# A change to a kernel

A Trainium2 kernel in Tile. Each change is traced through the code before it is run; then its result is given, and at the end why.

## The inputs

From the reference program:

~~~python
D_MODEL = 1024
BATCH = 1
SEQ = 1024
DEPTH = 1
GRID_W = 64
CTX_LEN = 256
ATT_HEADS = 16
ATT_KV_HEADS = 4
ATT_HEAD_DIM = 64
ATT_GROUP = ATT_HEADS // ATT_KV_HEADS
WINDOW = 128
ATT_BLOCK = 128
ROPE_BASE = 10000.0
ATT_SCALE = ATT_HEAD_DIM ** -0.5
ML_HEADS = 4
ML_QK_DIM = 128
ML_V_DIM = 256
ML_CHUNK = 128
D_FF = 2816
CONV_W = 3
EPS = 1e-6
NEG_INF = -1e30
ATT_Q_W = ATT_HEADS * ATT_HEAD_DIM
ATT_KV_W = ATT_KV_HEADS * ATT_HEAD_DIM
ML_QK_W = ML_HEADS * ML_QK_DIM
ML_V_W = ML_HEADS * ML_V_DIM
ML_GATE_W = 2 * 2 * ML_HEADS
IN_SPLITS = (ATT_Q_W, ATT_KV_W, ATT_KV_W, ML_QK_W, ML_QK_W, ML_V_W, ML_V_W, ML_GATE_W, D_MODEL, D_MODEL)
IN_W = ATT_Q_W + 2 * ATT_KV_W + 2 * ML_QK_W + 2 * ML_V_W + ML_GATE_W + 2 * D_MODEL
kernel_name = "hybrid_mlstm_swa_dit_layer"
_drawn_inputs = setup_inputs
def setup_inputs(seed: int = 0) -> dict:
    key = jax.random.key(seed)
    ks = jax.random.split(key, 24)
    f32 = jnp.float32
    def nrm(k, shape, scale):
        return jax.random.normal(k, shape, f32) * scale
    gate_offset = jnp.array([0.0, 3.0], f32).reshape(1, 1, 2, 1)
    return {
        "x": nrm(ks[0], (BATCH, SEQ, D_MODEL), 1.0),
        "c": nrm(ks[1], (BATCH, D_MODEL), 1.0),
        "ctx": nrm(ks[2], (BATCH, CTX_LEN, D_MODEL), 1.0),
        "c_ctx": nrm(ks[3], (D_MODEL,), 1.0),
        "w_mod": nrm(ks[4], (DEPTH, D_MODEL, 6 * D_MODEL), 0.5 * D_MODEL ** -0.5),
        "b_mod": nrm(ks[5], (DEPTH, 6 * D_MODEL), 0.02),
        "norm1_w": 1.0 + nrm(ks[6], (DEPTH, D_MODEL), 0.02),
        "w_in": nrm(ks[7], (DEPTH, D_MODEL, IN_W), D_MODEL ** -0.5),
        "q_norm_w": 1.0 + nrm(ks[8], (DEPTH, ATT_HEAD_DIM), 0.02),
        "k_norm_w": 1.0 + nrm(ks[9], (DEPTH, ATT_HEAD_DIM), 0.02),
        "attn_sink": nrm(ks[10], (DEPTH, ATT_HEADS), 0.5),
        "ml_gate_b": gate_offset + nrm(ks[11], (DEPTH, 2, 2, ML_HEADS), 0.3),
        "ml_norm_w": 1.0 + nrm(ks[12], (DEPTH, ML_V_W), 0.02),
        "w_branch_att": nrm(ks[13], (DEPTH, ATT_Q_W, D_MODEL), ATT_Q_W ** -0.5),
        "w_branch_ml": nrm(ks[14], (DEPTH, ML_V_W, D_MODEL), ML_V_W ** -0.5),
        "w_out": nrm(ks[15], (DEPTH, D_MODEL, D_MODEL), D_MODEL ** -0.5),
        "norm2_w": 1.0 + nrm(ks[16], (DEPTH, D_MODEL), 0.02),
        "w_up": nrm(ks[17], (DEPTH, D_MODEL, 2 * D_FF), D_MODEL ** -0.5),
        "conv_w": nrm(ks[18], (DEPTH, CONV_W, 2 * D_FF), CONV_W ** -0.5),
        "conv_b": nrm(ks[19], (DEPTH, 2 * D_FF), 0.02),
        "w_down": nrm(ks[20], (DEPTH, D_FF, D_MODEL), D_FF ** -0.5),
    }
def setup_inputs(seed=0):
    import zlib
    import numpy as np
    out = dict(_drawn_inputs(seed))
    spreads = {}
    factors = {'ctx': 4.151,
     'b_mod': 2.872,
     'norm1_w': 8.0,
     'q_norm_w': 8.0,
     'k_norm_w': 8.0,
     'attn_sink': 8.0,
     'ml_norm_w': 33.067,
     'norm2_w': 8.0,
     'conv_b': 8.0}
    for name, (base, spread) in spreads.items():
        noise = np.random.default_rng([zlib.crc32(name.encode()), seed]).standard_normal(out[name].shape)
        drawn = base * np.exp(spread * noise) if base else spread * noise
        out[name] = jnp.asarray(drawn.astype(out[name].dtype))
    for name, factor in factors.items():
        out[name] = (out[name] * factor).astype(out[name].dtype)
    return out
~~~

## The kernel

This version passes the check below. Parts that the changes do not touch are left out, as marked.

~~~python
import math
from contextlib import ExitStack, nullcontext
import concourse.bass as bass
import concourse.tile as tile
from concourse import mybir
from concourse._compat import with_exitstack
F32 = mybir.dt.float32
F32R = mybir.dt.float32r
AF = mybir.ActivationFunctionType
ALU = mybir.AluOpType
AX = mybir.AxisListType
PSUM = bass.MemoryType.PSUM
# ... lines 13 to 16 left out
NCTX = 256
# ... lines 18 to 20 left out
NCB = NCTX // P
NBLK = NT // P
HD = 64
# ... lines 24 to 41 left out
class Weights:
# ... lines 43 to 50 left out
    def pair(self, src, n, block=None):
# ... lines 52 to 59 left out
        h, lo = self.halves(i, n)
# ... lines 61 to 63 left out
    def halves(self, i, n):
        h = self.hp.tile([P, 2, self.W], F32R, tag="h", name=f"{self.name}h{i}")[:, :, :n]
        lo = self.lp.tile([P, 2, self.W], F32R, tag="l", name=f"{self.name}l{i}")[:, :, :n]
        return h, lo
# ... lines 68 to 85 left out
def layer_kernel(ctx: ExitStack, tc: tile.TileContext, A: dict, out: bass.AP, dbg=None):
# ... lines 87 to 124 left out
    kx_d = dr.tile([NCB, P, MLH * DQK], F32, name="kx_d")
    vx_d = dr.tile([NCB, P, MLH * DV], F32, name="vx_d")
# ... lines 127 to 133 left out
    with ExitStack() as st:
        at = attention_setup(E, st)
        stage_startup(E, at)
# ... lines 137 to 140 left out
        if dbg.get("stop") != "hT":
            stage_attention(E, st, at)
# ... lines 143 to 201 left out
def attention_setup(E, st):
    nc, tc, A = E.nc, E.tc, E.A
    ap = st.enter_context(tc.tile_pool(name="at1", bufs=1, reuse_waits="tile"))
    at = Ctx()
# ... lines 206 to 233 left out
    Vc = ap.tile([P, NCB, NKV, P], F32R, name="Vc")
    at.__dict__.update(maskA=maskA, mask7=mask7, nsink=nsink, sink=sink, qw=qw, TA=TA, TB=TB, KcA=KcA, KcB=KcB, Vc=Vc, constants=constants, tables=tables)
    return at
def stage_startup(E, at):
# ... lines 238 to 240 left out
    with ExitStack() as st:
# ... lines 242 to 258 left out
        def load(i):
            t = block(f"x{i}")
            src = A["ctx"][i * P : (i + 1) * P] if i < NCB else A["x"][(i - NCB) * P : (i - NCB + 1) * P]
            nc.sync.dma_start(t, src)
            return t
        def norm(i, t, late=None):
            junk = wp.tile([P, D], F32, tag="junk", name=f"xj{i}", bufs=1)
            with ExitStack() as pin:
                if late is not None:
                    pin.enter_context(tc.issue_after(late.ins))
                if i >= NCB + 3:
# ... lines 270 to 300 left out
        def turn_context(k2):
            pt = tp_tile(f"xct{k2}")
            for j in range(2):
                for c in range(NCB):
# ... lines 305 to 313 left out
        for i in range(2):
# ... lines 315 to 323 left out
            if i == 0:
                modulation(0)
                for c in range(NCB):
# ... lines 327 to 329 left out
        at.constants()
# ... lines 331 to 347 left out
        def both(ps, w, n, ks):
            for k in ks:
                for c in range(NCB):
# ... lines 351 to 360 left out
        def latents(n):
            for _ in range(min(n, len(pieces))):
                t, k = pieces.pop(0)
                if k == 0:
                    for c in range(4):
                        norm(NCB + 4 * t + c, X[4 * t + c], wts.last if t == 0 and c >= 2 else None)
                latent(t, k)
        pkc = [mm_tile(f"pkc{c}") for c in range(NCB)]
        both(pkc, wkc, 256, range(0, KT, 2))
        kc = [wp.tile([P, 256], F32, tag="kc", name=f"kc{c}", bufs=2) for c in range(NCB)]
        for c in range(NCB):
# ... lines 372 to 374 left out
        for c in range(4):
            X[c] = load(NCB + c)
        ps2 = s_tile("pvc")
        pvc = [ps2[:, c * 512 : (c + 1) * 512] for c in range(NCB)]
        both(pvc, wvc, 256, range(0, KT, 2))
        def context_values(prior):
            for c in range(NCB):
                pv = pvc[c][:, :256].rearrange("p (h d) -> p h d", d=HD)
                with tc.issue_after(prior[0].ins):
                    copy_act(nc, at.Vc[:, c, :, 0:HD], pv)
                with tc.issue_after(prior[1].ins):
                    nc.vector.tensor_tensor(at.Vc[:, c, :, HD:P], pv, at.Vc[:, c, :, 0:HD].bitcast(F32), op=ALU.subtract)
        def context_keys():
            for c in range(NCB):
# ... lines 389 to 401 left out
                nc.vector.tensor_tensor(kv4, kv4, at.qw[:, 1, None, :].to_broadcast([P, NKV, HD]), op=ALU.mult)
                kk, kl = k_stack(kf, NKV, f"c{c}")
                for src, dst in ((kk, at.KcA), (kl, at.KcB)):
# ... lines 405 to 409 left out
        for i in range(4):
            if i % 2:
                ps2 = s_tile(f"cx{i}")
                pcx = [ps2[:, c * 512 : (c + 1) * 512] for c in range(NCB)]
            else:
                pcx = [mm_tile(f"cx{i}_{c}") for c in range(NCB)]
            w = []
            for k in range(0, KT, 2):
# ... lines 418 to 425 left out
                if i == 1 and k < 4:
                    for c in range(2 * k, 2 * k + 4, 2):
                        X[4 + c // 2] = load(NCB + 4 + c // 2)
            if i == 2:
                at.tables(cs)
            if i == 0:
                context_keys()
            for c in range(NCB):
# ... lines 434 to 445 left out
def stage_attention(E, st, at):
    nc, tc, A, ident, expo, hT, wts, vecT = E.nc, E.tc, E.A, E.ident, E.expo, E.hT, E.wts, E.vecT
    mm_tile, tp_tile, s_tile, attT_d = E.mm_tile, E.tp_tile, E.s_tile, E.attT_d
    maskA, mask7, nsink, sink, TA, TB = at.maskA, at.mask7, at.nsink, at.sink, at.TA, at.TB
    KcA, KcB, Vc = at.KcA, at.KcB, at.Vc
# ... lines 451 to 457 left out
    def proj(g, b):
# ... lines 459 to 469 left out
        if g == 0:
            nc.vector.tensor_tensor(E.gtile[:, NCB + b], ps[:, 384:400], E.gb, op=ALU.add)
# ... lines 472 to 495 left out
    def stacks(g, b):
# ... lines 497 to 507 left out
        halves = slice(0, HD), slice(HD, P)
        for r in range(2):
            hi, lo = halves[r], halves[1 - r]
# ... lines 511 to 513 left out
        for r in range(2):
            hi, lo = halves[r], halves[1 - r]
# ... lines 516 to 555 left out
    def pv(g, b):
        n = f"{g}_{b}"
        Ps, b0, b1 = S3.pop((g, b))
        nk = b1 - b0 + NCB
        po = mm_tile(f"po{n}")
        parts = []
        def values(kb, prior=None):
            ph, plo = parts[kb]
# ... lines 564 to 567 left out
        for kb in range(nk):
# ... lines 569 to 574 left out
            parts.append((ph, plo))
# ... lines 576 to 632 left out
    done = 0
    mod_load(E, dp, 0)
    for n in range(N + 5):
        if n % 2 and done < 48:
            mod_product(E, dp, done, 48)
            done += 1
        if n < N:
            proj(*seq[n])
        if 0 <= n - 1 < N:
            stacks(*seq[n - 1])
        if n not in SKIPS and n < N + len(SKIPS):
            filler(n - sum(s < n for s in SKIPS))
        if 0 <= n - 3 < N:
            scores(*seq[n - 3])
        if 0 <= n - 4 < N:
            pv(*seq[n - 4])
        filled()
        if done < 48:
            mod_product(E, dp, done, 48)
            done += 1
def stage_mlstm(E, st):
    nc, tc, A, ident, expo, hT, wts, dr = E.nc, E.tc, E.A, E.ident, E.expo, E.hT, E.wts, E.dr
    mm_tile, tp_tile, s_tile, mlT_d, gtile = E.mm_tile, E.tp_tile, E.s_tile, E.mlT_d, E.gtile
    E.psx_s.close()
    psd = E.psx_s.enter_context(tc.tile_pool(name="ps_d", bufs=2, space=PSUM, reuse_waits="tile"))
    E.d_tile = lambda name: psd.tile([P, 512], F32, tag="d", name=name)
    mp = st.enter_context(tc.tile_pool(name="ml1", bufs=1, reuse_waits="tile"))
    kp = st.enter_context(tc.tile_pool(name="mlk", bufs=13, reuse_waits="tile"))
    vp = st.enter_context(tc.tile_pool(name="mlv", bufs=13, reuse_waits="tile"))
    mlw = mp.tile([P, 2 * MLH], F32, name="mlw")
    nc.sync.dma_start(mlw, A["ml_norm_w"])
    mlmask = mp.tile([P, 2, P], F32, name="mlmask")
    nc.sync.dma_start(mlmask, A["mlmask"])
    ones2 = mp.tile([P, 4], F32, name="ones2")
    nc.gpsimd.memset(ones2, 0.0)
    nc.gpsimd.memset(ones2[:, 0:1], 1.0)
    zz = mp.tile([P, P], F32, name="zz")
    nc.gpsimd.memset(zz, 0.0)
    ones = mp.tile([P, P], F32, name="onesm")
    nc.gpsimd.memset(ones, 1.0)
    def b512(name):
        return bp.tile([P, 512], F32R, tag="b512", name=name)
    H = {}
    def orders(h):
        f = list(range(NBLK))
        bk = [1, 0] + list(range(NBLK - 1, NCB - 1, -1))
        return [(0, f), (1, bk)] if h % 2 == 0 else [(1, bk), (0, f)]
    def v_tiles(h, j, src):
        vh = vp.tile([P, DVA], F32R, tag="VH", name=f"VH{h}_{j}")
        vl = vp.tile([P, DVA], F32R, tag="VL", name=f"VL{h}_{j}")
        nc.gpsimd.tensor_copy(vh[:, DV:DVA], ones2[:, 0:2])
        nc.gpsimd.tensor_copy(vl[:, DV:DVA], ones2[:, 2:4])
        split_from(nc, vh[:, 0:DV], vl[:, 0:DV], src)
        return vh, vl
    def load_kv(h):
        src, w = A["w_ml"][h], []
        for k2 in range(KT // 2):
            if h == 0 or k2 < KT // 2 - 1:
                hi, lo = wts.pair(src[:, 2 * k2 : 2 * k2 + 2, :], 384)
            else:
                hi, lo = wts.halves(f"kv{h}", 384)
                for j in range(2):
                    raw = bp.tile([P, 512], F32, tag="b512", name=f"wr{h}_{j}")[:, :384]
                    nc.sync.dma_start(raw, src[:, 2 * k2 + j, :])
                    E.wkv = split_from(nc, hi[:, j], lo[:, j], raw, both=True)
            w += [(hi[:, j], lo[:, j]) for j in range(2)]
        H.setdefault(h, {})["wkv"] = w
    def proj_kv(h):
        w = H[h].pop("wkv")
        ks, vs = [None] * NBLK, [None] * NBLK
        for j in orders(h)[0][1]:
            k = kp.tile([P, DQK], F32, tag="k", name=f"k{h}_{j}")
            if j < NCB:
                nc.sync.dma_start(k, E.kx_d[j][:, h * DQK : (h + 1) * DQK])
                vr = kp.tile([P, DV], F32, tag="vr", name=f"vr{h}_{j}", bufs=2)
                nc.sync.dma_start(vr, E.vx_d[j][:, h * DV : (h + 1) * DV])
                vs[j] = v_tiles(h, j, vr)
            else:
                ps = mm_tile(f"kv{h}_{j}")
                mm3(nc, ps[:, :384], hT, w, sl((j - NCB) * P, P), sl(0, 384))
# ... lines 713 to 718 stand in the diff
                branch_sums()
        H.setdefault(h, {}).update(k=ks, V=vs)
    def proj_q(h):
        w = wts.load(A["w_mlqo"][h], 384)
        H.setdefault(h, {})["wqo"] = w
        qT = []
        for t in range(2):
            ps = mm_tile(f"q{h}_{t}")
            mm3(nc, ps, w, hT, sl(0, DQK), sl(t * 512, 512))
            qh, ql = b512(f"qh{h}_{t}"), b512(f"ql{h}_{t}")
            split_from(nc, qh, ql, ps)
            qT.append((qh, ql))
        H[h]["qT"] = qT
    def trans_k(h):
        kT = []
        for t in range(2):
            pt = tp_tile(f"kT{h}_{t}")
            for c in range(4):
                nc.tensor.transpose(pt[:, c * P : (c + 1) * P], H[h]["k"][NCB + 4 * t + c], ident)
            kh, kl = b512(f"kh{h}_{t}"), b512(f"kl{h}_{t}")
            split_from(nc, kh, kl, pt)
            kT.append((kh, kl))
        H[h]["kT"] = kT
    def halves(h):
        return (1, 0) if h % 2 == 0 else (0, 1)
    def proj_o(h):
        w = H[h]["wqo"]
        sgs = [rp.tile([P, 2, 512], F32, tag="sg", name=f"sg{h}_{t}", bufs=2) for t in range(2)]
        for t in halves(h):
            for v in range(2):
                ps = mm_tile(f"mo{h}_{t}_{v}")
                mm3(nc, ps, w, hT, sl(DQK + v * P, P), sl(t * 512, 512))
                fn = AF.Sigmoid if h == MLH - 1 else AF.Copy
                nc.scalar.activation(sgs[t][:, v], ps, fn)
        H[h]["sg"] = sgs
    GC = {}
    def gate_math():
        with ExitStack() as s2:
            gp = s2.enter_context(tc.tile_pool(name="gt", bufs=1, reuse_waits="tile"))
            def t128(name):
                return gp.tile([P, P], F32, name=name)
            lf = gp.tile([P, NBLK, 8], F32, name="lf")
            gv = gtile.rearrange("p j (d f h) -> p j d f h", d=2, f=2)
            fin = gp.tile([P, NBLK, 8], F32, name="fin")
            nc.vector.tensor_copy(fin.rearrange("p j (d h) -> p j d h", d=2), gv[:, :, :, 1])
            e = gp.tile([P, NBLK, 8], F32, name="ge")
            nc.scalar.activation(e, fin, AF.Abs)
            nc.scalar.activation(e, e, AF.Exp, scale=-1.0)
            u1 = gp.tile([P, NBLK, 8], F32, name="gu")
            nc.vector.tensor_scalar(u1, e, 1.0, None, op0=ALU.add)
            nc.scalar.activation(lf, u1, AF.Ln)
            r1 = gp.tile([P, NBLK, 8], F32, name="gr")
            nc.vector.tensor_scalar(r1, u1, -1.0, None, op0=ALU.add)
            nc.vector.tensor_tensor(e, e, r1, op=ALU.subtract)
            nc.vector.reciprocal(r1, u1)
            nc.vector.tensor_tensor(e, e, r1, op=ALU.mult)
            nc.vector.tensor_tensor(lf, lf, e, op=ALU.add)
            nc.vector.scalar_tensor_tensor(lf, fin, 0.0, lf, op0=ALU.min, op1=ALU.subtract)
            Ic, Fc = t128("Ic"), t128("Fc")
            nc.gpsimd.memset(Ic, 0.0)
            nc.gpsimd.memset(Fc, 0.0)
            row = gp.tile([1, 2 * P], F32, name="grow_s")
            nc.gpsimd.memset(row[:, 0:P], NEG)
            nc.gpsimd.memset(row[:, P : 2 * P], 0.0)
            def place(dst, src_of):
                d4 = dst.rearrange("p (d x) -> p d x", d=2)
                f3 = d4[:, 0, 0:40].rearrange("p (h j) -> p h j", h=4)
                b3 = d4[:, 1, 0:40].rearrange("p (h j) -> p h j", h=4)
                nc.vector.tensor_copy(f3, src_of(0, 0, NBLK))
                nc.vector.tensor_copy(b3[:, :, 1::-1], src_of(1, 0, NCB))
                nc.vector.tensor_copy(b3[:, :, NBLK - 1 : NCB - 1 : -1], src_of(1, NCB, NBLK))
            place(Ic, lambda d, a, z: gv[:, a:z, d, 0].rearrange("p j h -> p h j"))
            lf4 = lf.rearrange("p j (d h) -> p j d h", d=2)
            place(Fc, lambda d, a, z: lf4[:, a:z, d].rearrange("p j h -> p h j"))
            def to_rows(src, name):
                pt = tp_tile(f"gT{name}")
                nc.tensor.transpose(pt[:, :P], src, ident)
                o = t128(name)
                nc.vector.tensor_copy(o[0:64], pt[0:64, :P])
                nc.vector.tensor_copy(o[64:128], pt[64:128, P - 1 :: -1] if False else pt[64:128, 0:P][:, ::-1])
# ... lines 799 to 851 left out
    def rowidx(d, h, c):
        if d == 0:
            j = c
        else:
            j = (NCB - 1 - c) if c < NCB else NCB + (NBLK - 1 - c)
        return d * 64 + h * NBLK + j
    DM = {}
    def masked(h):
        for i in range(2):
            for d, _ in orders(h):
                t = i ^ d
                u = DM[h, t, d] = wp.tile([P, 4, P], F32, tag="ub", name=f"ub{h}_{t}_{d}", bufs=4)
                r0 = d * 64 + h * NBLK + NCB + 4 * (t if d == 0 else 1 - t)
# ... lines 865 to 871 left out
    def decays(h, pin):
        with pin:
            for i in range(2):
                for d, _ in orders(h):
                    t = i ^ d
                    r0 = d * 64 + h * NBLK + NCB + 4 * (t if d == 0 else 1 - t)
# ... lines 878 to 881 left out
    def states(h):
# ... lines 883 to 885 left out
        def update(d, i, c):
# ... lines 887 to 892 left out
            nc.vector.scalar_tensor_tensor(kl, ks[c], wk, kh.bitcast(F32), op0=ALU.mult, op1=ALU.subtract)
            pd = psd.tile([P, 512], F32, tag="d", name=f"dC{nm}")
            mm3(nc, pd[:, :DVA], [(kh, kl)], [VA[c]], sl(0, P), sl(0, DVA))
            if i == 0:
                Cs[d] = wp.tile([P, DVA], F32, tag=f"C{d}", name=f"C{nm}", bufs=1)
                nc.vector.tensor_copy(Cs[d], pd[:, :DVA])
            else:
                nc.vector.scalar_tensor_tensor(
                    Cs[d], Cs[d], GC["dec"][:, r : r + 1], pd[:, :DVA], op0=ALU.mult, op1=ALU.add
                )
            if i >= NCB - 1:
                ch = wp.tile([P, DVA], F32R, tag=f"CH{d}", name=f"CH{nm}", bufs=3)
                cl = wp.tile([P, DVA], F32R, tag=f"CL{d}", name=f"CL{nm}", bufs=3)
                split_from(nc, ch, cl, Cs[d])
                CHL[d][i + 1] = (ch, cl)
        for i in range(EARLY):
            for d, order in orders(h):
                update(d, i, order[i])
        H[h].update(update=update, CHL=CHL)
    def core(h):
        hd = H[h]
        col = GC["col"]
        qT, kT = hd["qT"], hd["kT"]
        VA, CHL, update = hd["V"], hd["CHL"], hd["update"]
        SD = [[None, None], [None, None]]
        pS = []
        for t in range(2):
            pS.append(mm_tile(f"S{h}_{t}"))
            for c in range(4):
                mm3(nc, pS[t][:, c * P : (c + 1) * P], [kT[t]], [qT[t]], sl(c * P, P), sl(c * P, P))
        for t, d in [(i ^ d, d) for i in range(2) for d, _ in orders(h)]:
            Dm = DM.pop((h, t, d))
            nc.vector.tensor_tensor(Dm, pS[t].rearrange("p (c t) -> p c t", c=4)[:, :: (1, -1)[d]], Dm, op=ALU.mult)
            sh, slo = b512(f"sh{h}_{t}_{d}"), b512(f"sl{h}_{t}_{d}")
            split_from(nc, sh, slo, Dm.rearrange("p c t -> p (c t)"))
            SD[d][t] = (sh, slo)
        hf = rp.tile([P, NB, DV], F32, tag="hf", name=f"hf{h}", bufs=1)
        def output(d, i, c, first):
            r = rowidx(d, h, c)
            nm = f"{h}_{d}_{i}"
            cc = c - NCB
            t, o = cc // 4, (cc % 4) * P
            ps = tp_tile(f"o{nm}")
            mm3(nc, ps[:, :DVA], [SD[d][t]], [VA[c]], sl(o if d == 0 else 3 * P - o, P), sl(0, DVA))
            pi = (E.fl_tile if (i + d) % 2 else tp_tile)(f"i{nm}")
            mm3(nc, pi[:, :DVA], [qT[t]], [CHL[d].pop(i)], sl(o, P), sl(0, DVA))
            num = wp.tile([P, 260], F32, tag="num", name=f"nm{nm}", bufs=3)
            nc.scalar.activation(num[:, :257], pi[:, :257], AF.Copy, scale=col("wI", r))
            nc.vector.tensor_tensor(num[:, :257], num[:, :257], ps[:, :257], op=ALU.add)
            nq = num[:, 256:257]
            nc.vector.scalar_tensor_tensor(num[:, 257:258], nq, -1.0, col("em", r), op0=ALU.mult, op1=ALU.max)
            nc.vector.tensor_tensor(num[:, 257:258], num[:, 257:258], nq, op=ALU.max)
            nc.vector.reciprocal(num[:, 258:259], num[:, 257:258])
            if first:
                nc.gpsimd.tensor_scalar(hf[:, cc], num[:, :DV], num[:, 258:259], 1.0, op0=ALU.mult, op1=ALU.mult)
            else:
                nc.vector.scalar_tensor_tensor(
                    hf[:, cc], num[:, :DV], num[:, 258:259], hf[:, cc], op0=ALU.mult, op1=ALU.add
                )
        seen = set()
        for i in range(NBLK):
            if EARLY <= i < NBLK - 1:
                for d, order in orders(h):
                    update(d, i, order[i])
            if i >= NCB:
                for d, order in orders(h):
                    output(d, i, order[i], order[i] not in seen)
                    seen.add(order[i])
        hd["hf"] = hf
    def readout(h):
        hf, sgs = H[h]["hf"], H[h]["sg"]
        for t in halves(h):
            if h < MLH - 1:
                nc.scalar.activation(sgs[t], sgs[t], AF.Sigmoid)
            rr = rp.tile([P, 8], F32, tag="rr", name=f"rr{h}_{t}", bufs=2)
            for c in range(4):
                junk = rp.tile([P, 512], F32, tag="mo", name=f"rj{h}_{t}_{c}", bufs=2)
                nc.scalar.activation(junk[:, :DV], hf[:, 4 * t + c], AF.Square, accum_out=rr[:, c : c + 1])
            nc.gpsimd.tensor_scalar(rr[:, 0:4], rr[:, 0:4], 1.0 / DV, EPS, op0=ALU.mult, op1=ALU.add)
            nc.gpsimd.tensor_tensor(rr[:, 4:8], rr[:, 0:4], expo[:, 0:4], op=ALU.pow)
# ... lines 973 to 981 stand in the diff
                    nc.tensor.transpose(pt[:, c * P : (c + 1) * P], hf[:, 4 * t + c, v * P : (v + 1) * P], ident)
                o = rp.tile([P, 512], F32, tag="mo", name=f"mo{h}_{t}_{v}", bufs=2)
                nc.vector.scalar_tensor_tensor(o, pt, mlw[:, 2 * h + v : 2 * h + v + 1], sgs[t][:, v], op0=ALU.mult, op1=ALU.mult)
                nc.sync.dma_start(mlT_d[h * DV + v * P : h * DV + (v + 1) * P, t * 512 : (t + 1) * 512], o)
    E.sums_d = {n: dr.tile([P, 4, KT // 2, 512], F32, name=f"{n}_d") for n in ("s_ba", "t_at", "s_bm")}
    SUMS = [(n, i) for n in ("s_ba", "t_at", "s_bm") for i in range(KT // 2)]
    def branch_sums():
        n, i = SUMS.pop(0)
        two = [rp.tile([P, 4, DV], F32, tag="sg", name=f"{n}{i}_{j}", bufs=2) for j in range(2)]
        x, y, z, w = [t.rearrange("p c d -> p (c d)")[:, o : o + 512] for t in two for o in (0, 512)]
        tt = nc.vector.tensor_tensor
        if n[0] == "s":
            wb = A["w" + n[1:]]
            for o, src in ((x, wb[0, :, i]), (y, wb[1, :, i]), (z, wb[1, :, i + 4]), (w, wb[0, :, i + 4])):
                nc.scalar.dma_start(o, src)
            tt(z, y, z, op=ALU.add)
            tt(y, x, y, op=ALU.subtract)
            tt(x, z, x, op=ALU.subtract)
            tt(w, w, x, op=ALU.subtract)
            res = z, x, y, w
        else:
            for o, r, t in ((x, i, 0), (y, i, 1), (w, i + 4, 0), (z, i + 4, 1)):
                nc.scalar.dma_start(o, E.attT_d[r * P : (r + 1) * P, t * 512 : (t + 1) * 512])
            tt(x, y, x, op=ALU.subtract)
            tt(y, z, y, op=ALU.subtract)
            tt(z, z, x, op=ALU.subtract)
            tt(w, w, z, op=ALU.subtract)
            res = x, z, y, w
        for j, o in enumerate(res):
            nc.sync.dma_start(E.sums_d[n][:, j, i], o)
    gate_math()
    bp = st.enter_context(tc.tile_pool(name="mlb", bufs=15, reuse_waits="tile"))
    wp = st.enter_context(tc.tile_pool(name="mlw", bufs=2, reuse_waits="tile"))
    rp = st.enter_context(tc.tile_pool(name="mlr", bufs=2, reuse_waits="tile"))
    load_kv(0)
    proj_kv(0)
    trans_k(0)
    states(0)
    proj_q(0)
    masked(0)
    decays(0, nullcontext())
    for h in range(MLH):
        core(h)
        proj_o(h)
        readout(h)
        if h + 1 < MLH:
            load_kv(h + 1)
        if h + 1 < MLH:
# ... lines 1030 to 1036 stand in the diff
            turn(h)
        if h + 1 < MLH:
            proj_q(h + 1)
            for _ in range((3, 4, 3)[h]):
                branch_sums()
def stage_tail(E, st):
    nc, tc, A, ident, expo, vecT, dr, out, dbg = E.nc, E.tc, E.A, E.ident, E.expo, E.vecT, E.dr, E.out, E.dbg
    attT_d, mlT_d, sga_d, sgm_d = E.attT_d, E.mlT_d, E.sga_d, E.sgm_d
    mm_tile, tp_tile, s_tile = E.mm_tile, E.tp_tile, E.s_tile
    V_N2, V_BM, V_CB, V_CW = 24, 32, 80, 124
    tp1 = st.enter_context(tc.tile_pool(name="tl1", bufs=1, reuse_waits="tile"))
    sX, sA = ExitStack(), ExitStack()
    left = lambda name, bufs: sX.enter_context(tc.tile_pool(name=name, bufs=bufs, reuse_waits="tile"))
    xts = [left(f"xt{i}", 8) for i in range(6)]
    rawp, op4p, op2p = left("ffr", 2), left("ffo", 10), left("ffq", 4)
    xts.append(left("xt6", 8))
    nx = [0]
    def op4(name, dt=F32R):
        return op4p.tile([P, 1024], dt, tag="o4", name=name)
    def op2(name, dt=F32R):
        return op2p.tile([P, 512], dt, tag="o2", name=name)
    def load_raw(src, nm, ks=range(2)):
        raws = {}
        for k4 in ks:
            raws[k4] = raw = rawp.tile([P, 4, 512], F32, tag="raw", name=f"{nm}r{k4}")
            for k2 in range(2):
                E.lastw = nc.sync.dma_start(raw[:, 2 * k2 : 2 * k2 + 2], src[:, 4 * k4 + 2 * k2 : 4 * k4 + 2 * k2 + 2, :])
        return raws
    def load_w(src, nm, gate=None, ks=range(2), raws=None):
        out = []
        for k4 in ks:
            raw = (raws or load_raw(src, nm, [k4]))[k4]
            for k2 in range(2):
                if gate is not None:
                    two = raw[:, 2 * k2 : 2 * k2 + 2]
                    nc.vector.tensor_tensor(two, two, gate[:, None, :].to_broadcast([P, 2, 512]), op=ALU.mult)
                h, lo = op4(f"{nm}h{k4}_{k2}"), op4(f"{nm}l{k4}_{k2}")
                E.wh = split_from(nc, h, lo, raw[:, 2 * k2 : 2 * k2 + 2].rearrange("p k c -> p (k c)"))
                for j in range(2):
                    out.append((h[:, j * 512 : (j + 1) * 512], lo[:, j * 512 : (j + 1) * 512]))
        return out
    xm_d = dr.tile([L, D], F32, name="xm_d")
    y1_d = dr.tile([D, L], F32, name="y1_d")
    sM = ExitStack()
    mp = sM.enter_context(tc.tile_pool(name="tlm", bufs=1, reuse_waits="tile"))
    gp = sM.enter_context(tc.tile_pool(name="tlg", bufs=1, reuse_waits="tile"))
    def x512(name, dt=F32R, pool=None):
        if pool is None:
            pool = nx[0] % 56 // 8
            nx[0] += 1
        return xts[pool].tile([P, 512], dt, tag="x", name=name)
    g1b = tp1.tile([P, D], F32, name="g1b")
    g2b = tp1.tile([P, D], F32, name="g2b")
    m2 = E.m2[:, 1:3]
    tiles = [(n, t, c) for n in range(2) for t in range(2) for c in range(4)]
    def place(n, t, c):
        r0 = n * 512 + c * P
        return slice(r0, r0 + P), slice(t * 512, (t + 1) * 512)
    def ahead(pool, src, tag, nm, bufs, order):
        got, todo = {}, list(order)
        def take(*which):
            while todo and (which not in got or len(got) < bufs - 4):
                j = todo.pop(0)
                got[j] = pool.tile([P, 512], F32, tag=tag, name=f"{nm}{j[0]}{j[1]}{j[2]}", bufs=bufs)
                rs, ts = place(*j)
                nc.scalar.dma_start(got[j], src[rs, ts])
            return got.pop(which, None)
        return take
    t0, t1 = slice(0, 512), slice(512, 1024)
    tt = nc.vector.tensor_tensor
    def factors(src, wb, T, S):
        rows = lambda k, t: lambda k0: src[(k + k0) * P : (k + k0 + 2) * P, t].rearrange("(k p) t -> p k t", p=P)
        cols8 = lambda n, k: lambda k0: wb[n][:, k + k0 : k + k0 + 2]
        sums = lambda s, i: lambda k0: s[:, i, k0 : k0 + 2]
        return [
            (rows(0, t0), cols8(0, 0)), (rows(4, t0), cols8(0, 4)), (sums(T, 1), sums(S, 1)), (sums(T, 0), sums(S, 0)),
            (sums(T, 2), sums(S, 2)), (rows(4, t1), sums(S, 3)), (sums(T, 3), cols8(1, 4)),
        ]
    sd = E.sums_d
    FACT = {
# ... lines 1117 to 1165 left out
        got, before = {}, y1
# ... lines 1167 to 1696 left out
def host_arrays(inp):
# ... lines 1698 to 1729 left out
    def halves(w):
        return np.stack([pk(w[:, :512]), pk(w[:, 512:])])
    a["w_ba"], a["w_bm"], a["w_o"] = halves(f["w_branch_att"][0]), halves(f["w_branch_ml"][0]), halves(f["w_out"][0])
# ... lines 1733 to 1736 left out
    a["w_dn"] = halves(f["w_down"][0])
# ... lines 1738 to 1770 left out
~~~

## The check

Each version is built for the chip and then run in the instruction-level simulator with its race detector on. The run must end, and the outputs must be finite and agree with the reference within bounds. A version can fail by a data race, a semaphore race, a deadlock, NaN or inf, wrong values, a read of memory that it has not written, or a refusal by the build. The simulator fills memory that was never written with NaN and refuses most reads of bytes that still belong to an earlier tile. Tile gives a tile its slot at its first write; tiles of one tag take their slots in the order in which the code first writes them, while other ready work may be reordered; a deadlock over slots is found when the kernel is built.

## Change 1, to the kernel above

~~~diff
--- before.py
+++ after.py
@@ -713,6 +713,9 @@
                 kc = copy_act(nc, k, ps[:, 0:DQK], scale=DQK ** -0.5)
                 vs[j] = v_tiles(h, j, ps[:, 128:384])
             ks[j] = k
+            if h:
+                at = (2, 3)
+                turn(h - 1, [i for i in range(2) if at[i] == len(vs) - vs.count(None)])
             if h and j == orders(h)[0][1][5]:
                 decays(h, tc.issue_after(kc.ins))
             if h == 0 and j - NCB in (0, 3):
@@ -973,9 +976,9 @@
             for c in range(4):
                 x = hf[:, 4 * t + c]
                 E.turned = nc.vector.tensor_scalar(x, x, rr[:, 4 + c : 5 + c], None, op0=ALU.mult)
-    def turn(h):
+    def turn(h, parts=(0, 1)):
         hf, sgs = H[h]["hf"], H[h]["sg"]
-        for t in halves(h):
+        for t in [halves(h)[i] for i in parts]:
             for v in range(2):
                 pt = tp_tile(f"mt{h}_{t}_{v}")
                 for c in range(4):
@@ -1030,7 +1033,6 @@
             masked(h + 1)
         if h + 1 < MLH:
             proj_kv(h + 1)
-            turn(h)
             trans_k(h + 1)
             states(h + 1)
         if h == MLH - 1:
~~~

### Trace

1. Hunks.
 a) `proj_kv(h)`: after `ks[j] = k`, for h > 0, calls `turn(h - 1, [...])` with a parts list computed from how many `vs` entries are filled.
 b) `turn` gains `parts=(0, 1)` and walks `[halves(h)[i] for i in parts]`. It touches `tp_tile` PSUM, tag "mo" (2 slots), `hf`, tag "sg", and DRAM `mlT_d`.
 c) The main loop drops `turn(h)` between `proj_kv(h + 1)` and `trans_k(h + 1)`.

2. Names. `turn` and `halves` are locals of `stage_mlstm`, both defined before the first `proj_kv(0)`. `at = (2, 3)` is local to `proj_kv`, and no printed line there uses another `at`. For h = 0, `if h:` skips, so `H[-1]` is never looked up.

3. Does each part run exactly once? `vs = [None] * NBLK` has 10 entries: NCB = 2 and NB = 8 latent blocks. Each trip fills one entry, in the context branch or through `v_tiles(h, j, ps[:, 128:384])`. `vs.count(None)` compares tuples with None, which gives a plain False.
 h = 1 has order 1, 0, 9, 8, ..., 2. Trip 1: count 1, list []. Trip 2 (j = 0): count 2, list [0]. Trip 3 (j = 9): count 3, list [1]. Trips 4 to 10: counts 4 to 10, list [].
 h = 2 has order 0, 1, 2, ...; part 0 comes after j = 1 and part 1 after j = 2. h = 3 repeats h = 1. Both halves are written for heads 0, 1 and 2.

4. Is head 3 still written? `if h == MLH - 1:` keeps `turn(h)` with the default (0, 1). All four heads reach `mlT_d`, in disjoint row and column ranges.

5. Are the inputs ready? `core(h)` stores `hd["hf"]`, `proj_o(h)` stores "sg", and `readout(h)` applies the sigmoid and scales `hf` by `rr`. All are traced before `load_kv(h + 1)` and `proj_kv(h + 1)`. With `turn(h - 1, ...)` inside `proj_kv(h)`, the index names the head just read out. `H[h - 1]` is never popped for "hf" or "sg".

6. Could "sg" (2 slots, shared with `branch_sums`) be reclaimed early? `branch_sums()` inside `proj_kv` runs only under `if h == 0`, where no turn happens. The others follow `proj_q(h + 1)`, after the moved turn. The next `proj_o` is later still, so no new "sg" tile is traced between `proj_o(h)` and the last reader of its two sg tiles.

7. `hf` has bufs=1. Its next allocation is in `core(h + 1)`, after both parts. Tag "mo" goes readout junks, four `o` tiles, next readout junks: the same sequence as before. Each `o` is released by its DMA.

8. PSUM. The tp order was: decay work if it uses tp (those lines are left out), four turn tiles, two kT tiles. Now the turn tiles come first. Each `pt` is 512 fp32, 2 KiB, one bank, written by TensorE and read once by `scalar_tensor_tensor` into `o`. Its release needs "mo", sg and `mlw`, none of which waits on later code. The kv projection's `ps` may be open nearby, but two live tiles do not share a bank, and the tile dependencies carry the waits between TensorE and VectorE.

9. Can a slot cycle form with `decays(h, tc.issue_after(kc.ins))`? That fires at `orders(h)[0][1][5]`, trip 6, after both parts. Its edge points back to the `kc` copy of trip 6. That copy needs its k slot and projection: 10 k tiles against 13 slots, and the old ones were last read in the previous `update` calls or `trans_k`, all earlier. A turn instruction needs only earlier work. `masked(h + 1)` sits before `proj_kv`; whatever prior it uses has to exist already, and it is not created by turn. `E.turned`, despite its name, is set in `readout`, so the move does not rebind it.

10. Operands. The transpose of fp32 `hf` with `ident` into PSUM and the VectorE op with PSUM input `pt`, sg from SBUF and a `[P, 1]` scalar are unchanged in shape. VectorE takes one PSUM tensor, which the Trainium skill's PSUM page permits. The `k`, VH and VL writes interleaved around them touch other tiles. No pool grows, so space is unchanged.

11. Removed block: it carried no explicit wait. `trans_k(h + 1)` reads `H[h + 1]["k"]`, filled by `H.setdefault(h, {}).update(k=ks, V=vs)`, independent of turn. `mlT_d` is read only by later code, after every write.

12. Weighing: no fault found. The riskiest access is the early read of sg and `hf` amid the next head's projection. It is closed by `readout(h)` preceding `proj_kv(h + 1)`. The forecast is a pass; a small doubt remains in the unprinted decay lines.

Verdict before the run: it passes the check (chance of passing: 94 in 100).

### Result

The version passed the check. It also gave the right result on a Trainium2 chip.

## Why change 1 passed

A near version produced NaN or inf:

~~~text
NonfiniteError: mlT_d_65 has 65536 nan elements, 100%
~~~

From that version to this one:

~~~diff
--- before.py
+++ after.py
@@ -714,6 +714,6 @@
                 vs[j] = v_tiles(h, j, ps[:, 128:384])
             ks[j] = k
-            if h and j >= NCB:
-                at = (2, 4)
+            if h:
+                at = (2, 3)
                 turn(h - 1, [i for i in range(2) if at[i] == len(vs) - vs.count(None)])
             if h and j == orders(h)[0][1][5]:
~~~

The easiest place to break is the selector `at[i] == len(vs) - vs.count(None)`, which must be true exactly once for each half. `vs` has 10 entries and one is filled per trip, so the count runs 1 to 10. Every order begins with the two context blocks (1, 0 for odd h; 0, 1 for even h), so count 2 falls on a context block and count 3 on the first latent block. With `if h:` and `at = (2, 3)` both trips are tested, and `halves(h)[0]` and `halves(h)[1]` are each turned once for heads 0 to 2. Head 3 keeps its full `turn(h)`.

The near version guarded the call with `j >= NCB`. Count 2 then has j of 0 or 1, so the call is skipped, and later counts never equal 2. Part 0 was never turned; count 4 still reached part 1. Half of the columns of `mlT_d` for heads 0 to 2 stayed unwritten, and never-written memory is NaN. The message fits: 65536 = 128 × 512, one full `o` block, 100% NaN. The message does not say which block of `mlT_d` it is. The rule comes from the code and from the checker's NaN fill.

The early move itself is safe because `readout` precedes `proj_kv(h + 1)`; `branch_sums` in `proj_kv` runs for h = 0 alone, where no turn happens.

The trace in hindsight. The forecast was right. Step 3 decided it: it ran the counts 1, 2, 3 for h = 1 and h = 2 and found lists [], [0], [1], so each half is written once. Steps 4 to 7 closed the last head and the life of `hf` and "sg". Step 8 left open whether the decay lines use tp tiles, step 9 took the prior used by `masked` on trust, and step 11 rested on tail lines left out for "`mlT_d` is read only by later code". The simulator pass settles these for the checker, and the correct result on the chip settles the outcome of that run there.

To carry over. When a whole call is split into parts fired by a loop count, list the count at every trip together with any guard on the loop index, and confirm that each part fires exactly once for every loop order.
